# Block with pooling, state-space scan, gated projection and convolved feed-forward

A Trainium2 kernel in Tile, and a series of changes to it. Each change is traced through the code, then its result is given.

The kernel walks 2056 token columns in five sub-blocks: `prep_x` scales and squares each one, splits it into high and low F32R parts and builds a reciprocal RMS row in `rstd`, and `units` multiplies it with blocks of `w_in` as three matmuls per k step. The products leave PSUM through a multiply by `rst[i]`; the state-space branch gathers them in `ut` and stores them to `u_d`, while `s5_load`, `s5_scan` and `s5_out` run as background steps between units. Later stages read DRAM scratch tensors back for the gate and output projection, the convolved up-projection and the down-projection with the final norm. Loads and stores are issued on `nc.sync`, arithmetic is shared among the vector, scalar and GpSimd engines, and matmuls accumulate in small PSUM pools. No semaphore is written by hand: reads and writes of each tile are tracked, and a tile waits for a slot of its tag until an earlier tile has had its last access.

## The inputs

The reference program's inputs, by name, type and shape:

~~~text
x_prompt: float32 [1, 2048, 1024]
x_sample: float32 [8, 1, 1024]
state_s5_re: float32 [1, 8, 32, 64]
state_s5_im: float32 [1, 8, 32, 64]
state_pool: float32 [1, 8, 15, 512]
state_ffn_conv: float32 [1, 8, 2, 5632]
norm_mix_g: float32 [1, 1024]
w_in: float32 [1, 1024, 1024]
s5_a_re: float32 [1, 32, 64]
s5_a_im: float32 [1, 32, 64]
s5_log_dt: float32 [1, 32]
s5_b_re: float32 [1, 32, 64, 16]
s5_b_im: float32 [1, 32, 64, 16]
s5_c_re: float32 [1, 32, 16, 64]
s5_c_im: float32 [1, 32, 16, 64]
s5_d: float32 [1, 512]
s5_w_glu: float32 [1, 512, 512]
pool_w: float32 [1, 4, 128, 128]
pool_scale: float32 [1, 512]
w_out: float32 [1, 1024, 1024]
norm_ffn_g: float32 [1, 1024]
ffn_w_up: float32 [1, 1024, 5632]
ffn_conv_w: float32 [1, 3, 5632]
ffn_conv_b: float32 [1, 5632]
ffn_w_down: float32 [1, 2816, 1024]
norm_final_g: float32 [1024]
~~~

## The kernel

This version passes the check below. Parts that the changes do not touch are left out, as marked.

~~~python
from contextlib import ExitStack
import numpy as np
import concourse.bacc as bacc
import concourse.bass as bass
import concourse.tile as tile
from concourse import mybir
from concourse.bass_utils import run_bass_kernel_spmd
F32 = mybir.dt.float32
F32R = mybir.dt.float32r
I32 = mybir.dt.int32
AF = mybir.ActivationFunctionType
ALU = mybir.AluOpType
AX = mybir.AxisListType
PSUM = bass.MemoryType.PSUM
DRAM = bass.MemoryType.DRAM
D = 1024
SEQ = 2048
NS = 8
TOK = SEQ + NS
G = 32
CH = 16
FF = 2816
NJ = FF // 128
HJ = NJ // 2
O_11, O_21, O_22, O_T1, O_T2, O_T3, O_T4 = range(7)
EPS = 1e-6
KT = D // 128
SUBS = [(0, 512), (512, 512), (1024, 512), (1536, 264), (1800, 256)]
HALVES = [[0, 1], [2, 3, 4]]
CSUBS = [(256 * i, 256) for i in range(6)] + [(1536, 264), (1800, 256)]
PARTS = [[0, 1], [2, 3], [4, 5], [6], [7]]
CW = 264
PLO = ('s3', '22')
UNITS = [(0, 256, 256), (512, 256, 256), (1024, 256, 256), (1536, 264, 256)]
WINDOWS = (2, 4, 8, 16)
C_G1, C_G2, C_GF, C_PS, C_CW, C_CB, C_N = 0, 8, 16, 24, 28, 28 + 132, 28 + 132 + 44
P_BX, P_BXS, P_CL, P_CLS, P_N = 96, 96 + 512, 96 + 1024, 96 + 1536, 96 + 2048
OPW = 400
BGO = 50
XHP = 1
def build(tc, a):
    nc = tc.nc
    V, S, P, T, Y = nc.vector, nc.scalar, nc.gpsimd, nc.tensor, nc.sync
    es = ExitStack()
    with es:
        dram = es.enter_context(tc.tile_pool(name="dram", bufs=1, space=DRAM))
        u_d = [[dram.tile([128, 8, 128], F32, name=f"u_d{m}_{h}") for h in range(2)] for m in range(4)]
        us_d = [dram.tile([128, NS], F32, name=f"us_d{m}") for m in range(4)]
        y_d = [[dram.tile([8, 128, 128], F32, name=f"y_d{m}_{h}") for h in range(2)] for m in range(4)]
        ys_d = [dram.tile([128, NS], F32, name=f"ys_d{m}") for m in range(4)]
        z_d = [dram.tile([4, 128, n], F32, name=f"z_d{i}") for i, (_, n) in enumerate(CSUBS)]
        x1_d = [dram.tile([KT, 128, n], F32, name=f"x1_d{i}") for i, (_, n) in enumerate(CSUBS)]
        xn_d = [dram.tile([KT, 128, n], F32, name=f"xn_d{i}") for i, (_, n) in enumerate(CSUBS)]
        op_d = [dram.tile([7, HJ, 128, n], F32, name=f"op_d{i}") for i, (_, n, _) in enumerate(UNITS)]
        x2_d = [dram.tile([4, 128, n], F32, name=f"x2_d{i}") for i, (_, n) in enumerate(CSUBS)]
        ops_d = [dram.tile([128, 4, OPW], F32, name=f"ops_d{q}") for q in range(8)]
        tab_d = [dram.tile([128, 2, 4, 128], F32, name=f"tab_d{q}") for q in range(8)]
        const = es.enter_context(tc.tile_pool(name="const", bufs=1))
        ones = const.tile([128, 128], F32, name="ones")
        P.memset(ones, 1.0)
        cst = const.tile([128, C_N], F32, name="cst")
        def col(c0, i):
            return cst[:, c0 + i:c0 + i + 1]
        ep = ExitStack()
        psA = ep.enter_context(tc.tile_pool(name="psA", bufs=3, space=PSUM))
        def split(hi, lo, src, eng=None):
            S.copy(out=hi, in_=src)
            (eng or V).tensor_tensor(out=lo, in0=src, in1=hi.bitcast(F32), op=ALU.subtract)
        def split_scaled(hi, lo, src, g):
            S.activation(out=hi, in_=src, func=AF.Copy, scale=g)
            V.scalar_tensor_tensor(out=lo, in0=src, scalar=g, in1=hi.bitcast(F32), op0=ALU.mult, op1=ALU.subtract)
        def mm3(ps, w, r):
            K = len(r)
            for k in range(K):
                wh, wl = w(k)
                rh, rl = r[k]
                T.matmul(ps, lhsT=wh, rhs=rh, start=k == 0, stop=False)
                T.matmul(ps, lhsT=wh, rhs=rl, start=False, stop=False)
                T.matmul(ps, lhsT=wl, rhs=rh, start=False, stop=k == K - 1)
        def load_w(pool, src, kk, tag, eng=None, bufs=None):
            raw = pool.tile([128, kk, 128], F32, tag=tag + "r", name=tag + "r")
            Y.dma_start(out=raw, in_=src)
            hi = pool.tile([128, kk, 128], F32R, tag=tag + "h", name=tag + "h", bufs=bufs)
            lo = pool.tile([128, kk, 128], F32R, tag=tag + "l", name=tag + "l", bufs=bufs)
            split(hi, lo, raw, eng)
            return lambda k: (hi[:, k, :], lo[:, k, :])
        misc = es.enter_context(tc.tile_pool(name="misc", bufs=2))
        psm = [ep.enter_context(tc.tile_pool(name="psM", bufs=1, space=PSUM, reuse_waits="tile"))]
        ident = const.tile([128, 128], F32, name="ident")
        def rstd_bcast(ssum, out, n):
            nb = (n + 127) // 128
            v = misc.tile([128, 8], F32, tag="rs_v", name="rs_v")
            s = misc.tile([128, 8], F32, tag="rs_s", name="rs_s")
            r = misc.tile([128, 8], F32, tag="rs_r", name="rs_r")
# ... lines 95 to 102 left out
            ps = psm[0].tile([128, 512], F32, tag="ms", name="ps_rb")
            for b in range(nb):
                w = min(128, n - b * 128)
                dg = misc.tile([128, 128], F32, tag="rs_d", name="rs_d")
                V.tensor_scalar(out=dg[:, :w], in0=ident[:, :w], scalar1=r[:, b:b + 1], scalar2=None, op0=ALU.mult)
                T.matmul(ps[:, b * 128:b * 128 + w], lhsT=ones, rhs=dg[:, :w], start=True, stop=True)
            S.copy(out=out, in_=ps[:, :n])
        def rstd_from(acc, out, n):
            nb = (n + 127) // 128
            ps = psm[0].tile([128, 512], F32, tag="ms", name="ps_st")
            if n % 128:
                V.memset(ps[:, 0:nb], 1.0)
            for b in range(nb):
                w = min(128, n - b * 128)
                T.matmul(ps[0:w, b:b + 1], lhsT=acc[:, b * 128:b * 128 + w], rhs=ones[:, 0:1], start=True, stop=True)
            rstd_bcast(ps[:, 0:nb], out, n)
        def y_load(ce, i):
            t0, n = CSUBS[i]
            last = i == len(CSUBS) - 1
            npt = n - NS if last else n
            half = t0 // 1024
            c0, ncn = (t0 - half * 1024) // 8, npt // 8
            out = []
            for m in range(4):
                yr = ce.tile([128, CW], F32, tag=f"yr{m}", name="yr")
                yh, yl = (ce.tile([128, CW], F32R, tag=f"y{x}{m}", name=f"y{x}") for x in "hl")
                Y.dma_start(out=yr[:, 0:npt].rearrange("p (t c) -> p t c", t=8),
                            in_=y_d[m][half][:, :, c0:c0 + ncn].rearrange("t p c -> p t c"))
                def nat(t):
                    return t[:, 0:npt].rearrange("p (c t) -> p c t", t=8)
# ... lines 133 to 140 left out
        cA = el.enter_context(tc.tile_pool(name="cA", bufs=1))
        sp = el.enter_context(tc.tile_pool(name="sp", bufs=1, reuse_waits="tile"))
        psW = el.enter_context(tc.tile_pool(name="psW", bufs=1, space=PSUM, side="right"))
        ec = es.enter_context(ExitStack())
        with ExitStack() as er_:
            xp = er_.enter_context(tc.tile_pool(name="xp", bufs=2, side="right"))
            wp = er_.enter_context(tc.tile_pool(name="wp", bufs=2, side="right"))
            exa = ExitStack()
            xpa = exa.enter_context(tc.tile_pool(name="xpa", bufs=1))
            epar = ExitStack()
            par = epar.enter_context(tc.tile_pool(name="par", bufs=1))
            xr = {}
            pair = {}
            rst, wts = {}, {}
            def prep_x(i):
                t0, n = SUBS[i]
                tiles = []
                acc = xp.tile([128, 512], F32, tag="acc", name="acc", bufs=1)
                for k in range(KT):
                    raw = xp.tile([128, 512], F32, tag="xraw", name="xraw", bufs=3)
                    Y.dma_start(out=raw[:, :n], in_=a["xT"][k, :, t0:t0 + n])
                    if i < 4:
                        pool = xp if i % 2 else xpa
                        hi = pool.tile([128, 520], F32R, tag=f"xh{k}", name="xh", bufs=1)
                        lo = pool.tile([128, 520], F32R, tag=f"xl{k}", name="xl", bufs=1)
                        pair[k] = (hi, lo)
                    else:
                        hi, lo = (t[:, SUBS[3][1]:] for t in pair[k])
                    split_scaled(hi[:, :n], lo[:, :n], raw[:, :n], col(C_G1, k))
                    tiles.append((hi[:, :n], lo[:, :n]))
                    if k == 0:
                        S.activation(out=acc[:, :n], in_=raw[:, :n], func=AF.Square)
                    else:
                        sq = xp.tile([128, 512], F32, tag="sq", name="sq")
                        S.activation(out=sq[:, :n], in_=raw[:, :n], func=AF.Square)
                        P.tensor_tensor(out=acc[:, :n], in0=acc[:, :n], in1=sq[:, :n], op=ALU.add)
                xr[i] = tiles
                if i == 0:
                    Y.dma_start(out=ident, in_=a["ident"])
                if i < 4:
                    rs = pair["rs"] = xp.tile([128, 520], F32, tag="rstd", name="rstd", bufs=2)
                else:
                    rs = pair["rs"][:, SUBS[3][1]:]
                rstd_from(acc[:, :n], rs[:, :n], n)
                rst[i] = rs
            Y.dma_start(out=cst, in_=a["cst"])
            wts[0] = load_w(wp, a["w_in"][0], KT, "w")
# ... lines 188 to 190 left out
            def double(tab, ta, n, wc, w2, ng):
                sh = [128, 2, ng, n]
                wcb = wc.unsqueeze(1).unsqueeze(3).to_broadcast(sh)
                old, new = tab[:, :, :, 0:n], tab[:, :, :, n:2 * n]
                for h in range(2):
                    V.tensor_tensor(out=ta[:, h, :, 0:n], in0=old[:, 1 - h], in1=w2[:, h].unsqueeze(2).to_broadcast([128, ng, n]), op=ALU.mult)
                V.tensor_tensor(out=new, in0=old, in1=wcb, op=ALU.mult)
                V.tensor_tensor(out=new, in0=new, in1=ta[:, :, :, 0:n], op=ALU.add)
            def s5_params(par, tmp):
                prm = tmp.tile([128, P_CL], F32, name="prm")
                Y.dma_start(out=prm, in_=a["s5p"][:, 0:P_CL])
                cl = par.tile([128, 2, G, CH], F32, name="cl")
                Y.dma_start(out=cl.rearrange("p i g h -> p (i g h)"), in_=a["s5p"][:, P_CL:P_N])
                sg = cA.tile([128, 1], F32, name="sg")
                Y.dma_start(out=sg, in_=a["sg"])
                dd = par.tile([16, G], F32, name="dd")
# ... lines 207 to 209 left out
                def new(ring=False):
                    if ring:
                        return tmp.tile([128, 32], F32, name="qr", tag="qr", bufs=4)
                    cnt[0] += 1
                    return tmp.tile([128, 32], F32, name=f"q{cnt[0]}", tag=f"q{cnt[0]}")
                def tt(x, y, op, ring=False):
                    o = new(ring)
                    V.tensor_tensor(out=o, in0=x, in1=y, op=op)
                    return o
                def ts(x, m, b, op0=ALU.mult, op1=ALU.add, ring=False):
                    o = new(ring)
                    V.tensor_scalar(out=o, in0=x, scalar1=m, scalar2=b, op0=op0, op1=op1)
                    return o
                def stt(x, m, y, op0=ALU.mult, op1=ALU.add):
                    o = new()
                    V.scalar_tensor_tensor(out=o, in0=x, scalar=m, in1=y, op0=op0, op1=op1)
                    return o
                def rnd(x, m):
                    t = ts(x, m, 12582912.0, ring=True)
                    return ts(t, 1.0, -12582912.0)
                def poly(x, cs):
                    p = ts(x, cs[0], cs[1], ring=True)
                    for c in cs[2:]:
                        p = tt(p, x, ALU.mult, ring=True)
                        p = ts(p, 1.0, c, ring=True)
                    return p
                def exp(x):
                    x = ts(x, 88.0, -87.0, ALU.min, ALU.max)
                    k = rnd(x, 1.4426950408889634)
                    r = stt(k, -0.693359375, x)
                    r = stt(k, 2.12194440054690583e-4, r)
                    p = poly(r, [1 / 5040., 1 / 720., 1 / 120., 1 / 24., 1 / 6., 0.5, 1.0, 1.0])
                    e = ts(k, 127.0, 8388608.0, ALU.add, ALU.mult, ring=True)
                    ei = tmp.tile([128, 32], I32, name="ei")
                    V.tensor_copy(out=ei, in_=e)
                    return tt(p, ei.bitcast(F32), ALU.mult)
                dt = exp(ld)
                er = exp(tt(dt, ar, ALU.mult))
                PH = tmp.tile([128, 9, G], F32, name="PH")
# ... lines 249 to 252 left out
                k9, r9, o9, s9, a9, b9 = (tmp.tile(W9, F32, name=f"n{x}") for x in "krosab")
                q9 = tmp.tile(W9, F32, name="nq")
                c9 = par.tile(W9, F32, name="nc")
                def ts9(o, x, m, b, op0=ALU.mult, op1=ALU.add):
                    V.tensor_scalar(out=o, in0=x, scalar1=m, scalar2=b, op0=op0, op1=op1)
                def st9(o, x, m, y, op0=ALU.mult, op1=ALU.add):
                    V.scalar_tensor_tensor(out=o, in0=x, scalar=m, in1=y, op0=op0, op1=op1)
                def rnd9(o, x, m):
                    ts9(o, x, m, 12582912.0)
                    ts9(o, o, 1.0, -12582912.0)
                def poly9(o, x, cs):
                    ts9(o, x, cs[0], cs[1])
                    for c_ in cs[2:]:
                        V.tensor_tensor(out=o, in0=o, in1=x, op=ALU.mult)
                        ts9(o, o, 1.0, c_)
# ... lines 268 to 292 left out
                w2 = par.tile([128, 8, 2, G], F32, name="w2")
                V.tensor_scalar(out=w2[:, :, 0, :], in0=q9[:, 1:9, :], scalar1=-1.0, scalar2=None, op0=ALU.mult)
                V.tensor_copy(out=w2[:, :, 1, :], in_=q9[:, 1:9, :])
                tab0 = par.tile([128, 2, G, 8], F32, name="tab0")
                ta0 = tmp.tile([128, 2, G, 4], F32, name="ta0")
# ... lines 298 to 302 left out
                PR = par.tile([128, 9, G], F32, name="PR")
                PI = par.tile([128, 9, G], F32, name="PI")
# ... lines 305 to 308 left out
                t4 = tmp.tile([128, 4, G], F32, name="t4")
                def cm(o, n, x):
                    xr_, xi_ = PR[:, 1:1 + n, :], PI[:, 1:1 + n, :]
                    yr = PR[:, x:x + 1, :].to_broadcast([128, n, G])
                    yi = PI[:, x:x + 1, :].to_broadcast([128, n, G])
                    V.tensor_tensor(out=t4[:, :n], in0=xi_, in1=yi, op=ALU.mult)
                    V.tensor_tensor(out=PR[:, o:o + n, :], in0=xr_, in1=yr, op=ALU.mult)
                    V.tensor_tensor(out=PR[:, o:o + n, :], in0=PR[:, o:o + n, :], in1=t4[:, :n], op=ALU.subtract)
                    V.tensor_tensor(out=t4[:, :n], in0=xi_, in1=yr, op=ALU.mult)
                    V.tensor_tensor(out=PI[:, o:o + n, :], in0=xr_, in1=yi, op=ALU.mult)
                    V.tensor_tensor(out=PI[:, o:o + n, :], in0=PI[:, o:o + n, :], in1=t4[:, :n], op=ALU.add)
# ... lines 320 to 322 left out
                RR = par.tile([128, 8, G], F32, name="RR")
                RI = par.tile([128, 8, G], F32, name="RI")
# ... lines 325 to 329 left out
                m8 = tt(m4, m4, ALU.mult)
                den = tt(tt(ar, ar, ALU.mult, True), tt(ai, ai, ALU.mult, True), ALU.add)
                inv = new()
                V.reciprocal(out=inv, in_=den)
                e1 = ts(PR[:, 1, :], 1.0, -1.0)
                ei_ = PI[:, 1, :]
                qr = tt(tt(tt(e1, ar, ALU.mult, True), tt(ei_, ai, ALU.mult, True), ALU.add, True), inv, ALU.mult)
                qi = tt(tt(tt(ei_, ar, ALU.mult, True), tt(e1, ai, ALU.mult, True), ALU.subtract, True), inv, ALU.mult)
                def p3(c0):
                    return prm[:, c0:c0 + 512].rearrange("p (g h) -> p g h", h=CH)
                def b3(x):
                    return x.unsqueeze(2).to_broadcast([128, G, CH])
                X, XS = p3(P_BX), p3(P_BXS)
                V.tensor_scalar(out=XS, in0=XS, scalar1=sg, scalar2=None, op0=ALU.mult)
                CL, CLS = cl[:, 0], cl[:, 1]
                V.tensor_scalar(out=CL, in0=CL, scalar1=sg, scalar2=-1.0, op0=ALU.mult, op1=ALU.mult)
                BX = par.tile([128, G, CH], F32, name="BX")
                BXS = par.tile([128, G, CH], F32, name="BXS")
                tb = tmp.tile([128, G, CH], F32, name="tb")
# ... lines 349 to 354 left out
                keep = cA.tile([128, 5, G], F32, name="keep")
# ... lines 356 to 360 left out
            def s5_build(qd):
# ... lines 362 to 365 left out
                ops = sp.tile([128, 4, OPW], F32, tag="ops", name="ops", bufs=2)
                M1t = pool.tile([128, 4, CH, 8], F32, tag="M1", name="M1")
                M1 = M1t.rearrange("p g h s -> p g s h")
                tm = pool.tile([128, 4, 9, CH], F32, tag="tm", name="tm")
                def rep(x, n):
                    return x[:, gs, :].unsqueeze(2).to_broadcast([128, 4, n, CH])
                def pw(x, n):
                    return x[:, 0:n, gs].rearrange("p t g -> p g t").unsqueeze(3).to_broadcast([128, 4, n, CH])
# ... lines 374 to 376 left out
                Z = ops[:, :, 256:400].rearrange("p g (t h) -> p g t h", h=CH)
# ... lines 378 to 381 left out
                kt = pool.tile([16, 4, 128], F32, tag="kt", name="kt")
                ps = psm[0].tile([128, 4, 128], F32, tag="ms", name="ps_tr")
                for i in range(4):
                    T.transpose(out=ps[:, i, :], in_=M1t[:, i].rearrange("p h s -> p (h s)"), identity=ident)
                S.copy(out=ops[:, :, 0:128], in_=ps)
                pk = psm[0].tile([128, 4, 128], F32, tag="ms", name="ps_kt")
                for i in range(4):
                    T.matmul(pk[0:16, i, :], lhsT=q["BX"][:, g0 + i, :], rhs=ops[:, i, 256:384], start=True, stop=True)
                S.copy(out=kt, in_=pk[0:16])
                dg = pool.tile([16, 4, CH], F32, tag="dg", name="dg")
                V.tensor_tensor(out=dg, in0=ident[0:16, 0:16].unsqueeze(1).to_broadcast([16, 4, CH]),
                                in1=q["dd"][:, gs].unsqueeze(2).to_broadcast([16, 4, CH]), op=ALU.mult)
                V.tensor_tensor(out=kt[:, :, 0:CH], in0=kt[:, :, 0:CH], in1=dg, op=ALU.add)
# ... lines 395 to 397 left out
                tab = sp.tile([128, 2, 4, 128], F32, tag="tab", name="tab", bufs=2)
                ta = pool.tile([128, 2, 4, 64], F32, tag="ta", name="ta")
# ... lines 400 to 404 left out
            hs = cA.tile([128, 2, G, NS], F32, name="hs")
            Y.dma_start(out=hs, in_=a["s5h"])
            bus = cA.tile([128, G, NS], F32, name="bus")
            hcar = cA.tile([128, G], F32, name="hcar")
            gcar = cA.tile([128, G], F32, name="gcar")
            def s5_load(half, qd):
                m, r0 = qd // 2, (qd % 2) * 64
                U = sp.tile([128, 4, 144], F32, tag="U", name="U", bufs=2)
# ... lines 413 to 422 left out
                ops = sp.tile([128, 4, OPW], F32, tag="ops", name="opsl", bufs=2)
                Y.dma_start(out=ops, in_=ops_d[qd])
                tab = sp.tile([128, 2, 4, 128], F32, tag="tab", name="tabl", bufs=2)
                Y.dma_start(out=tab, in_=tab_d[qd])
                lds[half, qd] = [U, ops, tab]
            def v4(x):
                return x.rearrange("p (b j) c -> p b j c", j=2)
            def s5_scan(half, qd):
                U, ops, tab = lds[half, qd]
                n = 128 if half == 0 else 136
                gq = slice(qd * 4, qd * 4 + 4)
                gi = sp.tile([128, 4], F32, tag="gi", name="gi")
                if half == 1:
                    wc, wsn = pwr["w7"]
                    x2 = sp.tile([128, 4], F32, tag="gx2", name="gx2")
# ... lines 438 to 441 left out
                w = psW.tile([128, 2, 512], F32, tag="W", name="psw")
                for i in range(4):
                    T.matmul(w[:, i // 2, (i % 2) * 136:(i % 2) * 136 + n], lhsT=ops[:, i, 0:128], rhs=U[:, i, 8:8 + n],
                             start=True, stop=True)
                w4 = w[:, :, 0:272].rearrange("p b (j c) -> p b j c", c=136)
                wv = w4[:, :, :, 0:128]
                C, Sg = v4(tab[:, 0]), v4(tab[:, 1])
                t1 = sp.tile([128, 4, 128], F32, tag="t1", name="t1")
                t2 = sp.tile([128, 4, 128], F32, tag="t2", name="t2")
# ... lines 451 to 456 left out
                gsn = sp.tile([128, 4, 128], F32, tag="gsn", name="gsn")
                for i in range(4):
                    g = qd * 4 + i
                    V.tensor_tensor_scan(out=gsn[:, i, :], data0=pwr["m8"][:, g:g + 1].to_broadcast([128, 128]), data1=t1[:, i, :],
                                         initial=0.0 if half == 0 else gi[:, i:i + 1], op0=ALU.mult, op1=ALU.add)
                if half == 0:
                    P.tensor_copy(out=gcar[:, gq], in_=gsn[:, :, 127])
# ... lines 464 to 467 left out
                H = sp.tile([128, 4, 137], F32, tag="H", name="H", bufs=2)
                V.tensor_tensor(out=H[:, :, 9:137], in0=t1, in1=t2, op=ALU.subtract)
                if half == 0:
                    P.memset(H[:, :, 8:9], 0.0)
                else:
                    P.tensor_copy(out=H[:, :, 0:8], in_=hs[:, 0, gq, :])
                    P.tensor_copy(out=H[:, :, 8], in_=hcar[:, gq])
                P.tensor_copy(out=hcar[:, gq], in_=H[:, :, 136])
                lds[half, qd].append(H)
            def s5_out(half, qd):
                U, ops, tab, H = lds.pop((half, qd))
                m, r0 = qd // 2, (qd % 2) * 64
                n = 128 if half == 0 else 136
                o = 136 - n
                yg = sp.tile([128, 4, 136], F32, tag="yg", name="yg", bufs=1)
                yps = psW.tile([128, 2, 512], F32, tag="Yp", name="psy")
                for i in range(4):
                    yo = yps[:, i // 2, (i % 2) * 136:(i % 2) * 136 + n]
                    T.matmul(yo, lhsT=ops[:, i, 128:256], rhs=U[:, i, o:136], start=True, stop=False)
                    T.matmul(yo, lhsT=ops[:, i, 272:400], rhs=H[:, i, o:136], start=False, stop=True)
                S.activation(out=v4(yg[:, :, 0:n]), in_=yps[:, :, 0:272].rearrange("p b (j c) -> p b j c", c=136)[:, :, :, 0:n], func=AF.Gelu)
                Y.dma_start(out=y_d[m][half][:, r0:r0 + 64].rearrange("t (h g) c -> t h g c", h=16), in_=yg[:, :, n - 128:n])
                if half == 1:
                    Y.dma_start(out=ys_d[m][r0:r0 + 64].rearrange("(h g) n -> h g n", h=16), in_=yg[0:16, :, 0:8])
            vcar = cA.tile([128, 4, 16], F32, name="vcar")
            P.memset(vcar, 0.0)
            icn = cA.tile([128, 4, 16], F32, name="icn")
            Y.dma_start(out=icn, in_=a["icn"])
            pw_ = cA.tile([128, 4, 128], F32, name="pw_")
            Y.dma_start(out=pw_, in_=a["pool_w"].rearrange("g c d -> c g d"))
            def pool_path(i, m, ps):
                t0, n = SUBS[i]
                rs = rst[i]
                w = WINDOWS[m]
                vt = vp.tile([128, 16 + 512], F32, tag="vt", name="vt", bufs=2)
                P.tensor_copy(out=vt[:, 0:16], in_=vcar[:, m, :])
                V.tensor_tensor(out=vt[:, 16:16 + n], in0=ps[:, :n], in1=rs[:, :n], op=ALU.mult)
                P.tensor_copy(out=vcar[:, m, :], in_=vt[:, n:n + 16])
                cur = vt
                for lv in range(m + 1):
                    d = 1 << lv
                    nx = vp.tile([128, 16 + 512], F32, tag=f"ws{lv % 2}", name="wsum", bufs=1)
# ... lines 510 to 512 left out
                pl = vp.tile([128, 512], F32, tag="pl", name="pl", bufs=2)
# ... lines 514 to 518 left out
                if i == len(SUBS) - 1:
# ... lines 520 to 522 left out
                    st = vp.tile([128, NS, 15], F32, tag="st", name="st", bufs=1)
                    Y.dma_start(out=st, in_=a["s_pool"][m])
                    sm = vp.tile([128, NS], F32, tag="sm", name="sm", bufs=1)
# ... lines 526 to 528 left out
                    so = vp.tile([128, NS, 15], F32, tag="so", name="so", bufs=1)
# ... lines 530 to 533 left out
            def pool_z(i, m, pl):
                t0, n = SUBS[i]
                pz = psA.tile([128, 512], F32, tag="mm", name="ps_z")
                T.matmul(pz[:, :n], lhsT=pw_[:, m, :], rhs=pl[:, :n], start=True, stop=True)
                zt = vp.tile([128, 512], F32, tag="zt", name="zt", bufs=2)
                S.activation(out=zt[:, :n], in_=pz[:, :n], func=AF.Copy, scale=col(C_PS, m))
                o = 0
                for c in PARTS[i]:
                    w = CSUBS[c][1]
                    Y.dma_start(out=z_d[c][m], in_=zt[:, o:o + w])
                    o += w
            uts = {}
            later = []
            def unit(half, m, i, wt):
                t0, n = SUBS[i]
                ps = psA.tile([128, 512], F32, tag="mm", name="ps_in")
                mm3(ps[:, :n], wt, xr[i])
# ... lines 551 to 554 left out
                if i == HALVES[half][0]:
                    uts[m] = xp.tile([128, 8, 128], F32, tag="ut", name="ut", bufs=2)
                ut = uts[m]
                last = i == len(SUBS) - 1
                npt = n - NS if last else n
                c0 = (t0 - half * 1024) // 8
                V.tensor_tensor(out=ut[:, :, c0:c0 + npt // 8].rearrange("p s c -> p c s"),
                                in0=ps[:, 0:npt].rearrange("p (c s) -> p c s", s=8),
                                in1=rst[i][:, 0:npt].rearrange("p (c s) -> p c s", s=8), op=ALU.mult)
                if last:
                    us = xp.tile([128, NS], F32, tag="us", name="us", bufs=2)
                    V.tensor_tensor(out=us, in0=ps[:, npt:n], in1=rst[i][:, npt:n], op=ALU.mult)
                    Y.dma_start(out=us_d[m], in_=us)
                if i == HALVES[half][-1]:
                    Y.dma_start(out=u_d[m][half], in_=ut)
            def flush():
                todo, later[:] = later[:], []
                for f in todo:
                    f()
            def units(half, ms, subs=None, k=1):
                for m in ms:
                    if m not in wts:
                        wts[m] = load_w(wp, a["w_in"][m], KT, "w", P if half or m > 1 else V)
                for i in subs or HALVES[half]:
                    for m in ms:
                        todo, later[:] = later[:], []
                        unit(half, m, i, wts[m])
                        for f in todo:
                            f()
                        for _ in range(k):
                            back()
                if subs is None or subs[-1] == HALVES[half][-1]:
                    for m in ms:
                        del wts[m]
            bg = []
            def back():
                if bg:
                    p = tc.cur_priority
                    tc.cur_priority = p + BGO
                    bg.pop(0)()
                    tc.cur_priority = p
            def s5_queue(half):
                out = []
                for q in range(10):
                    if q < 8:
                        out.append(lambda q=q: s5_load(half, q))
                    if 1 <= q < 9:
                        out.append(lambda q=q - 1: s5_scan(half, q))
                    if 2 <= q:
                        out.append(lambda q=q - 2: s5_out(half, q))
                return out
            wts[1] = load_w(wp, a["w_in"][1], KT, "w")
# ... lines 607 to 609 left out
            with tc.tile_pool(name="tmp", bufs=1) as tmp:
                s5_params(par, tmp)
            units(0, (2,))
            vp = er_.enter_context(tc.tile_pool(name="vp", bufs=1, side="right"))
# ... lines 614 to 635 left out
            ce = ec.enter_context(tc.tile_pool(name="ce", bufs=1, reuse_waits="tile"))
            wg = []
            for e in range(4):
                raw = xp.tile([128, 4, 128], F32, tag="xraw", name="wgr", bufs=3)
                Y.dma_start(out=raw, in_=a["w_glu"][e])
                hi, lo = (ce.tile([128, 4, 128], F32R, name=f"wg{e}{x}") for x in "hl")
# ... lines 642 to 647 left out
        def s5_end():
# ... lines 649 to 651 left out
            sn = cA.tile([128, G, NS], F32, name="sn")
            sw = cA.tile([128, G], F32, name="sw")
# ... lines 654 to 659 left out
        if True:
            cw = ec.enter_context(tc.tile_pool(name="cw", bufs=1, side="right", reuse_waits="tile"))
            c2 = ec.enter_context(tc.tile_pool(name="c2", bufs=1, side="right", reuse_waits="tile"))
            ecr = ExitStack()
            cr = ecr.enter_context(tc.tile_pool(name="cr", bufs=2, side="right", reuse_waits="tile"))
            def res_w(src, kk, tag, eng):
                raw = cr.tile([128, kk, 128], F32, tag="wr", name=tag + "r")
                Y.dma_start(out=raw, in_=src)
                hi = cw.tile([128, kk, 128], F32R, name=f"{tag}h")
                lo = cw.tile([128, kk, 128], F32R, name=f"{tag}l")
                split(hi, lo, raw, eng)
                return lambda k: (hi[:, k, :], lo[:, k, :])
            def ct(tag, dt=F32, bufs=1, pool=None):
                return (pool or c2).tile([128, CW], dt, tag=tag, name=tag, bufs=bufs)
            def gate_in(i, y):
                t0, n = CSUBS[i]
                last = i == len(CSUBS) - 1
                npt = n - NS if last else n
                g = []
                for e in range(4):
# ... lines 680 to 684 left out
                for e in range(4):
                    ps = psA.tile([128, 512], F32, tag="mm", name="ps_g")
# ... lines 687 to 698 left out
            def out_proj(i, g):
                t0, n = CSUBS[i]
                acc = ct("acc")
                x1 = c2.tile([128, KT, CW], F32, tag="x1", name="x1", bufs=2)
                for d in range(KT):
                    xt = ct("xt", bufs=2)
                    Y.dma_start(out=xt[:, :n], in_=a["xT"][d, :, t0:t0 + n])
                    ps = psA.tile([128, 512], F32, tag="mm", name="ps_o")
                    mm3(ps[:, :n], lambda k: wo[d]((k + 4) % 8), g)
                    V.tensor_tensor(out=x1[:, d, :n], in0=ps[:, :n], in1=xt[:, :n], op=ALU.add)
                    if d == 0:
                        S.activation(out=acc[:, :n], in_=x1[:, d, :n], func=AF.Square)
                    else:
                        sq = ct("sq", bufs=2)
                        S.activation(out=sq[:, :n], in_=x1[:, d, :n], func=AF.Square)
# ... lines 714 to 716 left out
                Y.dma_start(out=x1_d[i].rearrange("k p n -> p k n"), in_=x1[:, :, :n])
                rs = ct("rs")
                rstd_from(acc[:, :n], rs[:, :n], n)
                for d in range(KT):
                    V.scalar_tensor_tensor(out=x1[:, d, :n], in0=x1[:, d, :n], scalar=col(C_G2, d), in1=rs[:, :n],
                                           op0=ALU.mult, op1=ALU.mult)
                Y.dma_start(out=xn_d[i].rearrange("k p n -> p k n"), in_=x1[:, :, :n])
            wo = []
            for d in range(8):
                wo.append(res_w(a["w_out"][d], KT, f"wo{d}", P if d % 2 else V))
            ecr.close()
            for i in range(len(CSUBS)):
                g = gate_in(i, y_load(ce, i) if i else y0)
                back()
                out_proj(i, g)
# ... lines 732 to 736 left out
        with ExitStack() as eb:
            rp = eb.enter_context(tc.tile_pool(name="rp", bufs=10, reuse_waits="tile"))
            ha = eb.enter_context(tc.tile_pool(name="ha", bufs=1, reuse_waits="tile"))
            hp = eb.enter_context(tc.tile_pool(name="hp", bufs=1, reuse_waits="tile"))
            b2 = eb.enter_context(tc.tile_pool(name="b2", bufs=2, side="right", reuse_waits="tile"))
            psB = [eb.enter_context(tc.tile_pool(name=f"psB{s_}", bufs=4, space=PSUM, side=s_, reuse_waits="tile"))
                   for s_ in ("right", "left")]
            def raw_tile():
                return rp.tile([128, 2 * 264], F32, tag="raw", name="raw")
            def tap(k, j):
                return cst[:, C_CW + k * 44 + j:C_CW + k * 44 + j + 1]
# ... lines 748 to 754 left out
                def cb(c0):
                    return cst[:, c0:c0 + 44].unsqueeze(2).to_broadcast([128, 2 * NJ, NS])
# ... lines 757 to 761 left out
            def prep_h(i, s):
                _, n, n2 = UNITS[i]
                ops = {}
                for o in ("11", "t2", "t1", "t3", "21", "22", "t4"):
                    ops[o] = [(hp if s else b2 if o == "t4" else ha).tile([128, 4, 264 if s else 256], F32R, tag=f"b{o}{x}{s}",
                                                                         name=f"b{o}{x}{s}", bufs=1)[:, :, :n] for x in "hl"]
                for q in range(2):
                    def ld(c, k0, m):
                        r = raw_tile()[:, 0:2 * n].rearrange("p (k c) -> p k c", k=2)
                        if m < n:
                            P.memset(r[:, :, m:n], 0.0)
                        Y.dma_start(out=r[:, :, :m], in_=xn_d[c][k0:k0 + 2].rearrange("k p n -> p k n"))
                        return r
                    def sp2(o, src):
                        hi, lo = ops[o]
                        split(hi[:, 2 * q:2 * q + 2], lo[:, 2 * q:2 * q + 2], src, P if o in ("t3", "t4") else V)
                    def sub(x, y, eng):
                        r = raw_tile()[:, 0:2 * n].rearrange("p (k c) -> p k c", k=2)
                        eng.tensor_tensor(out=r, in0=x, in1=y, op=ALU.subtract)
                        return r
# ... lines 782 to 797 left out
            def prep_w(j):
# ... lines 799 to 804 left out
                def spw(o, src):
                    hi = b2.tile([128, 4, 128], F32R, tag="wh", name="wh", bufs=8)
                    lo = b2.tile([128, 4, 128], F32R, tag="wl", name="wl", bufs=8)
                    src = src.rearrange("p (k m) -> p k m", k=4)
                    split(hi, lo, src, P if o in PLO else V)
                    ops[o] = (hi, lo)
                def comb(x, y, op):
                    r = raw_tile()[:, 0:512]
                    P.tensor_tensor(out=r, in0=x, in1=y, op=op)
                    return r
# ... lines 815 to 827 left out
            def sub2(o, x, y):
                P.tensor_tensor(out=o, in0=x, in1=y, op=ALU.subtract)
            def unit_up(j, i, W, H):
                t0, n, n2 = UNITS[i]
                last = i == len(UNITS) - 1
                N = n + n2
                npt = N - NS if last else N
                hg, hv = (b2.tile([128, 2 + 520], F32, tag=f"hup{x}", name="hup") for x in "gv")
                for h, jj in ((hg, j), (hv, NJ + j)):
                    P.tensor_copy(out=h[:, 0:2], in_=hcr[:, jj, :])
                u2, u4 = (b2.tile([128, 264], F32, tag=t, name=t) for t in ("u2", "u4"))
                def prod(w, h):
                    ps = psB[w in ("12", "s4", "22")].tile([128, 512], F32, tag="mm", name="ps_u")[:, :n]
                    (wh, wl), (hh, hl) = W[w], H[h]
                    for k in range(4):
                        T.matmul(ps, lhsT=wh[:, k], rhs=hh[:, k], start=k == 0, stop=False)
                        T.matmul(ps, lhsT=wh[:, k], rhs=hl[:, k], start=False, stop=False)
                        T.matmul(ps, lhsT=wl[:, k], rhs=hh[:, k], start=False, stop=k == 3)
                    return ps
                def cp(ps, tag):
                    t = b2.tile([128, 264], F32, tag=tag, name=tag, bufs=2 if tag == "p1" else 1)[:, :n]
                    S.copy(out=t, in_=ps)
                    return t
                def add(eng, o, x, y, op=ALU.add):
                    m = o.shape[-1]
                    eng.tensor_tensor(out=o, in0=x[:, :m], in1=y[:, :m], op=op)
# ... lines 854 to 865 left out
                for h, jj in ((hg, j), (hv, NJ + j)):
                    t = b2.tile([128, 528], F32, tag="cv" + str(len(cv)), name="cv", bufs=2 if cv else 4)
# ... lines 868 to 873 left out
                    if last:
# ... lines 875 to 877 left out
                        P.tensor_copy(out=hsn[:, jj, :], in_=h[:, 2 + npt:2 + N])
                    else:
                        P.tensor_copy(out=hcr[:, jj, :], in_=h[:, N:N + 2])
                S.activation(out=cv[0][:, :N], in_=cv[0][:, :N], func=AF.Gelu)
# ... lines 882 to 890 left out
                tt = b2.tile([128, 4, 264], F32, tag="tt", name="tt", bufs=1)
# ... lines 892 to 898 left out
            for ps_ in range(2):
                H = [prep_h(2 * ps_, 0)]
                W = prep_w(0)
                H.append(prep_h(2 * ps_ + 1, 1))
                if ps_ == 0:
                    hps = b2.tile([128, 2 * NJ, 2], F32, bufs=1, name="hps")
                    hsn = b2.tile([128, 2 * NJ, NS], F32, bufs=1, name="hsn")
                    hcr = b2.tile([128, 2 * NJ, 2], F32, bufs=1, name="hcr")
                    P.memset(hcr, 0.0)
                    base = b2.tile([128, 2 * NJ, NS], F32, bufs=1, name="base")
                    sample_base()
                for j in (x + y for x in range(HJ) for y in (0, HJ)):
                    if j:
                        W = prep_w(j)
# ... lines 913 to 916 left out
        with ExitStack() as ed:
            dA = ed.enter_context(tc.tile_pool(name="dA", bufs=2, reuse_waits="tile"))
            dB = ed.enter_context(tc.tile_pool(name="dB", bufs=2, reuse_waits="tile"))
            d2 = ed.enter_context(tc.tile_pool(name="d2", bufs=2, side="right", reuse_waits="tile"))
            psD = [ed.enter_context(tc.tile_pool(name="psD0", bufs=4, space=PSUM, side="right", reuse_waits="tile")),
                   ed.enter_context(tc.tile_pool(name="psD1", bufs=3, space=PSUM, reuse_waits="tile"))]
            psm[0] = ed.enter_context(tc.tile_pool(name="psM2", bufs=1, space=PSUM, reuse_waits="tile"))
            turn = {}
            def ring(tag, shape, dt, na, nb):
                k = turn[tag] = turn.get(tag, -1) + 1
                first = k % (na + nb) < na
                return (dA if first else dB).tile(shape, dt, tag=tag, name=tag, bufs=na if first else nb)
            def weights(op, p):
                def ld(blk):
                    r = ring("wr", [128, HJ * 128], F32, 3, 1)
                    Y.dma_start(out=r, in_=a["w_dn"][blk, p])
                    return r
                def comb(x, y, o):
                    P.tensor_tensor(out=x, in0=x, in1=y, op=o)
                if isinstance(op, int):
                    r = ld(op)
                else:
                    r = ld(op[0][0])
                    for blk, o in op[1:]:
                        comb(r, ld(blk), o)
                hi, lo = (ring(x, [128, HJ, 128], F32R, 1, 4) for x in ("wh", "wl"))
                split(hi, lo, r.rearrange("p (k m) -> p k m", k=HJ))
                return hi, lo
            def acts(op, i):
                n = UNITS[i][1]
                out = []
                for k0, k1 in ((0, 6), (6, HJ)):
                    K = k1 - k0
# ... lines 950 to 957 left out
            VU = [d2.tile([128, 4, 264], F32, tag=f"V{i}", name="V", bufs=1) for i in range(4)]
            U4 = [d2.tile([128, 4, 264], F32, tag=f"U{i}", name="U", bufs=1) for i in range(4)]
            ssq = [d2.tile([128, 264], F32, tag=f"ss{c}", name="ss", bufs=1) for c in range(8)]
            def residual(c, d, x):
                n = CSUBS[c][1]
                xt = d2.tile([128, 264], F32, tag="xt", name="xt1")[:, :n]
                Y.dma_start(out=xt, in_=x1_d[c][d])
                P.tensor_tensor(out=x, in0=x, in1=xt, op=ALU.add)
                if d == 0:
                    S.activation(out=ssq[c][:, :n], in_=x, func=AF.Square)
                else:
                    sq = d2.tile([128, 264], F32, tag="sq", name="sq")[:, :n]
                    S.activation(out=sq, in_=x, func=AF.Square)
                    P.tensor_tensor(out=ssq[c][:, :n], in0=ssq[c][:, :n], in1=sq, op=ALU.add)
            def final(c, top):
                t0, n = CSUBS[c]
                rs = d2.tile([128, 264], F32, tag="rs", name="rs")
                rstd_from(ssq[c][:, :n], rs[:, :n], n)
                low = d2.tile([128, 4, 264], F32, tag="low", name="low")
# ... lines 977 to 987 left out
            for name, wop, bop in steps:
                W = {}
                for i, (t0, n, n2) in enumerate(UNITS):
# ... lines 991 to 994 left out
                    for p in range(4):
# ... lines 996 to 998 left out
                        ps = psD[turn["ps"] % 7 > 3].tile([128, 512], F32, tag="mm", name="ps_d")[:, :n]
# ... lines 1000 to 1004 left out
                        elif name in ("p2", "p3"):
                            c = 2 * i + (name == "p3")
                            m = CSUBS[c][1]
                            x = d2.tile([128, 264], F32, tag="xo", name="xo")[:, :m]
# ... lines 1009 to 1026 left out
def _tile_w(w, kk):
    k, m = w.shape
    return np.ascontiguousarray(w.reshape(kk, 128, m // 128, 128).transpose(2, 1, 0, 3))
def _cols(v):
    return v.reshape(-1, 128).T
# ... lines 1032 to 1047 left out
    def dup(v):
        return np.concatenate([v, v], axis=0)
# ... lines 1050 to 1065 left out
OUTS = {
# ... lines 1067 to 1082 left out
def kernel(**inputs):
    arrays = layout(inputs)
    nc = bacc.Bacc("TRN2", target_bir_lowering=False, num_devices=1)
    aps = {k: nc.dram_tensor(k, v.shape, mybir.dt.from_np(v.dtype), kind="ExternalInput").ap() for k, v in arrays.items()}
    for k, s in OUTS.items():
        aps[k] = nc.dram_tensor("out_" + k, s, F32, kind="ExternalOutput").ap()
    with tile.TileContext(nc, schedule_with_timeline_sim=True) as tc:
        build(tc, aps)
    r = run_bass_kernel_spmd(nc, [arrays], core_ids=[0]).results[0]
    return unlayout({k: r["out_" + k] for k in OUTS})
~~~

## The check

Each version is built for the chip and then run in the instruction-level simulator with its race detector on. The run must end, and the outputs must be finite and agree with the reference within bounds. A version can fail by a data race (a PSUM bank conflict among them), a semaphore race, a deadlock, NaN or inf, wrong values, a read of memory that it has not written, or a refusal by the build. The simulator fills memory that was never written with NaN and refuses most reads of bytes that still belong to an earlier tile. Tile gives a tile its slot at its first write; tiles of one tag take their slots in the order in which the code first writes them, while other ready work may be reordered; a deadlock over slots is found when the kernel is built.

## Change 1, to the kernel above

~~~diff
--- before.py
+++ after.py
@@ -184,7 +184,6 @@
                 rstd_from(acc[:, :n], rs[:, :n], n)
                 rst[i] = rs
             Y.dma_start(out=cst, in_=a["cst"])
-            wts[0] = load_w(wp, a["w_in"][0], KT, "w")
             prep_x(0)
             pwr = {}
             lds = {}
~~~

The load of `a["w_in"][0]` ahead of `prep_x(0)` is removed, which leaves that load to the `if m not in wts` branch in `units`. Two things are to be checked: whether `wts[0]` is filled before any `unit` call reads it, and whether the two-slot `wr`, `wh` and `wl` tags of `wp` can be granted with the `w_in[1]` load written first.

The printed call `unit(half, m, i, wts[m])` stands in `units`, after a loop over `ms` that runs `wts[m] = load_w(wp, a["w_in"][m], KT, "w", P if half or m > 1 else V)` under `if m not in wts:`. For half 0 and m = 0 the engine is V, which is also what `(eng or V)` gave the removed load. `prep_x(0)`, which followed the removed line, uses no weights. Key 0 is therefore filled before `unit` reads it, and the matmuls of `mm3` wait for both writes of `split`.

Each `load_w` call writes one tile of `wr`, one of `wh` and one of `wl`, and `wp` gives each tag two slots. The code order is now `w_in[1]`, then `w_in[0]`. They are the first and second tiles of each tag, so both take empty slots and wait for no release. The two slots then hold exactly the pair that half 0 needs for m = 0 and 1. Each `wr` frees after its `split`, each `wh` and `wl` after its own last matmul. No wait closes on itself, and no tag of `wp` grows.

Verdict: it passes the check.

Result: the version passed the check.

## Change 2, on top of change 1

~~~diff
--- before.py
+++ after.py
@@ -151,7 +151,7 @@
             par = epar.enter_context(tc.tile_pool(name="par", bufs=1))
             xr = {}
             pair = {}
-            rst, wts = {}, {}
+            rst = {}
             def prep_x(i):
                 t0, n = SUBS[i]
                 tiles = []
@@ -175,12 +175,7 @@
                         S.activation(out=sq[:, :n], in_=raw[:, :n], func=AF.Square)
                         P.tensor_tensor(out=acc[:, :n], in0=acc[:, :n], in1=sq[:, :n], op=ALU.add)
                 xr[i] = tiles
-                if i == 0:
-                    Y.dma_start(out=ident, in_=a["ident"])
-                if i < 4:
-                    rs = pair["rs"] = xp.tile([128, 520], F32, tag="rstd", name="rstd", bufs=2)
-                else:
-                    rs = pair["rs"][:, SUBS[3][1]:]
+                rs = xp.tile([128, 512], F32, tag="rstd", name="rstd", bufs=2)
                 rstd_from(acc[:, :n], rs[:, :n], n)
                 rst[i] = rs
             Y.dma_start(out=cst, in_=a["cst"])
@@ -585,6 +580,7 @@
                 if subs is None or subs[-1] == HALVES[half][-1]:
                     for m in ms:
                         del wts[m]
+            wts = {}
             bg = []
             def back():
                 if bg:
~~~

The `ident` DMA in `prep_x` is removed, each `prep_x` call gets its own `[128, 512]` `rstd` tile from two buffers, and `wts = {}` moves below `units`. Two things are to be checked: whether `ident` is written before `rstd_bcast` and the transposes read it, and whether `rst[2]` has its last read before `rst[4]` needs that `rstd` slot.

The removed `Y.dma_start(out=ident, in_=a["ident"])` stood in `prep_x` ahead of `rstd_from`. `rstd_bcast` still reads `in0=ident[:, :w]`, and `s5_build` still passes `identity=ident`. These reads lose their producer, a fault of its own. Slots are granted in the build.

`rstd` has two slots and now five tiles. Those of i = 0 and 1 give way to 2 and 3, and the tile of 4 needs a slot of 2 or 3. `unit` reads `rst[i]` while writing `ut`, also a two-slot tag: in half 1 a `ut` opens at i == 2 and is released after `Y.dma_start(out=u_d[m][half], in_=ut)` at i == 4. `u_d` has four m per half, so a third `ut` is needed.

The circle closes. `S.copy(out=out, in_=ps[:, :n])` for i = 4 waits for `rst[2]` or `rst[3]`; both wait for the third m; its multiply waits for a `ut` slot; both held `ut` tiles wait for i == 4, which reads `rst[4]`. `ps_rb` meanwhile keeps the one `ms` slot. The build deadlocks.

Verdict: it deadlocks.

Result: the version deadlocked.

~~~text
DeadlockException: Deadlock detected!
Tile st_3186 (needed by I-3187, InstDMACopy from kernel.py::518) is waiting for a slot of tag 'st' (without tag= or offset=, a tile's tag is its name) of pool 'vp' (bufs=1); all of that tag's slots are held by st_2894.
Tile sm_2896 (needed by I-2897, InstTensorReduce from kernel.py::520) is waiting for a slot of tag 'sm' (without tag= or offset=, a tile's tag is its name) of pool 'vp' (bufs=1); all of that tag's slots are held by sm_2758.
Tile so_2900 (needed by I-2901, InstTensorCopy from kernel.py::524) is waiting for a slot of tag 'so' (without tag= or offset=, a tile's tag is its name) of pool 'vp' (bufs=1); all of that tag's slots are held by so_2762.
[cut]
~~~

## Change 3, to the kernel above

~~~diff
--- before.py
+++ after.py
@@ -151,7 +151,7 @@
             par = epar.enter_context(tc.tile_pool(name="par", bufs=1))
             xr = {}
             pair = {}
-            rst, wts = {}, {}
+            rst = {}
             def prep_x(i):
                 t0, n = SUBS[i]
                 tiles = []
@@ -175,16 +175,10 @@
                         S.activation(out=sq[:, :n], in_=raw[:, :n], func=AF.Square)
                         P.tensor_tensor(out=acc[:, :n], in0=acc[:, :n], in1=sq[:, :n], op=ALU.add)
                 xr[i] = tiles
-                if i == 0:
-                    Y.dma_start(out=ident, in_=a["ident"])
-                if i < 4:
-                    rs = pair["rs"] = xp.tile([128, 520], F32, tag="rstd", name="rstd", bufs=2)
-                else:
-                    rs = pair["rs"][:, SUBS[3][1]:]
+                rs = xp.tile([128, 512], F32, tag="rstd", name="rstd", bufs=2)
                 rstd_from(acc[:, :n], rs[:, :n], n)
                 rst[i] = rs
             Y.dma_start(out=cst, in_=a["cst"])
-            wts[0] = load_w(wp, a["w_in"][0], KT, "w")
             prep_x(0)
             pwr = {}
             lds = {}
@@ -586,6 +580,7 @@
                 if subs is None or subs[-1] == HALVES[half][-1]:
                     for m in ms:
                         del wts[m]
+            wts = {}
             bg = []
             def back():
                 if bg:
@@ -603,6 +598,8 @@
                     if 2 <= q:
                         out.append(lambda q=q - 2: s5_out(half, q))
                 return out
+            wts[0] = load_w(wp, a["w_in"][0], KT, "w")
+            Y.dma_start(out=ident, in_=a["ident"])
             wts[1] = load_w(wp, a["w_in"][1], KT, "w")
             units(0, (0, 1), [0])
             prep_x(1)
~~~

The `ident` DMA and the `w_in[0]` load move to just before the `w_in[1]` load, `wts = {}` moves below `units`, and each `prep_x` call takes its own `rstd` tile. Two things are to be checked: whether `ident` is written before `rstd_bcast` reads it within `prep_x(0)`, and whether `rst[2]` has its last read before `rst[4]` needs that `rstd` slot.

`prep_x(0)` runs `rstd_from` on 512 columns, so `rstd_bcast` makes four passes that read `in0=ident[:, :w]`. The `ident` DMA now stands after that call, in front of the `w_in[1]` load. Tracking makes the later DMA wait for those reads, so they would meet unwritten bytes, which the simulator fills with NaN. That fault needs a run, and the build comes before it.

The `rstd` tag has `bufs=2`, and every call writes its own tile: 0 and 1, then 2 and 3 in their slots, then 4, which needs a slot of 2 or 3. In half 1 a `ut`, likewise from two buffers, opens at i == 2, takes products scaled by `rst[2]`, `rst[3]` and `rst[4]`, and is stored at i == 4. Four m pass through `u_d`.

With two `ut` tiles open, the third m cannot do its i == 2 multiply. `rst[2]` and `rst[3]` therefore stay held, and the `S.copy` that would write `rst[4]` gets no slot. Without `rst[4]` neither open `ut` reaches its store. The stalled copy pins `ps_rb` in the single `ms` slot, and unread `ps_in` tiles pin `mm` slots. Slot granting deadlocks.

Verdict: it deadlocks.

Result: the version deadlocked.

~~~text
DeadlockException: Deadlock detected!
Tile st_3187 (needed by I-3188, InstDMACopy from kernel.py::518) is waiting for a slot of tag 'st' (without tag= or offset=, a tile's tag is its name) of pool 'vp' (bufs=1); all of that tag's slots are held by st_2895.
Tile sm_2897 (needed by I-2898, InstTensorReduce from kernel.py::520) is waiting for a slot of tag 'sm' (without tag= or offset=, a tile's tag is its name) of pool 'vp' (bufs=1); all of that tag's slots are held by sm_2759.
Tile so_2901 (needed by I-2902, InstTensorCopy from kernel.py::524) is waiting for a slot of tag 'so' (without tag= or offset=, a tile's tag is its name) of pool 'vp' (bufs=1); all of that tag's slots are held by so_2763.
[cut]
~~~

## Change 4, to the kernel above

~~~diff
--- before.py
+++ after.py
@@ -175,12 +175,7 @@
                         S.activation(out=sq[:, :n], in_=raw[:, :n], func=AF.Square)
                         P.tensor_tensor(out=acc[:, :n], in0=acc[:, :n], in1=sq[:, :n], op=ALU.add)
                 xr[i] = tiles
-                if i == 0:
-                    Y.dma_start(out=ident, in_=a["ident"])
-                if i < 4:
-                    rs = pair["rs"] = xp.tile([128, 520], F32, tag="rstd", name="rstd", bufs=2)
-                else:
-                    rs = pair["rs"][:, SUBS[3][1]:]
+                rs = xp.tile([128, 512], F32, tag="rstd", name="rstd", bufs=2)
                 rstd_from(acc[:, :n], rs[:, :n], n)
                 rst[i] = rs
             Y.dma_start(out=cst, in_=a["cst"])
~~~

In `prep_x` the `ident` DMA is removed, and every call, including the one for `i == 4`, now takes a `[128, 512]` `rstd` tile from two buffers. Two things are to be checked: whether `ident` is written before `rstd_bcast` and the transposes read it, and whether `rst[2]` has its last read before `rst[4]` needs that `rstd` slot.

Under `if i == 0:` the diff deletes the DMA into `ident`. Its readers remain, among them the `V.tensor_scalar` in `rstd_bcast`, once per 128 columns, and four `T.transpose` calls in each `s5_build`. Their operand has lost its fill. That is a second fault; a circle over slots is found when the kernel is built.

The deleted `rs = pair["rs"][:, SUBS[3][1]:]` put i == 4 into columns 264 to 519 of the tile of i == 3. Now i == 4 writes a fifth `rstd` tile into a tag of two, whose slots belong to `rst[2]` and `rst[3]`. `unit` reads both for every m of `u_d` in half 1, while filling a `ut` that it opens at i == 2 and stores at i == 4. `ut` also has two slots, against four m in `u_d`.

So the copy into `rst[4]` waits for the third m to finish with `rst[2]` or `rst[3]`. The third m waits for a `ut`. Both `ut` tiles wait for their i == 4 multiply, and that waits for `rst[4]`. `ps_rb` holds the only `ms` slot throughout, so any later transposes stop too. The build deadlocks.

Verdict: it deadlocks.

Result: the version deadlocked.

~~~text
DeadlockException: Deadlock detected!
Tile st_3186 (needed by I-3187, InstDMACopy from kernel.py::519) is waiting for a slot of tag 'st' (without tag= or offset=, a tile's tag is its name) of pool 'vp' (bufs=1); all of that tag's slots are held by st_2894.
Tile sm_2896 (needed by I-2897, InstTensorReduce from kernel.py::521) is waiting for a slot of tag 'sm' (without tag= or offset=, a tile's tag is its name) of pool 'vp' (bufs=1); all of that tag's slots are held by sm_2758.
Tile so_2900 (needed by I-2901, InstTensorCopy from kernel.py::525) is waiting for a slot of tag 'so' (without tag= or offset=, a tile's tag is its name) of pool 'vp' (bufs=1); all of that tag's slots are held by so_2762.
[cut]
~~~

## Change 5, to the kernel above

~~~diff
--- before.py
+++ after.py
@@ -586,6 +586,7 @@
                 if subs is None or subs[-1] == HALVES[half][-1]:
                     for m in ms:
                         del wts[m]
+            wts = {}
             bg = []
             def back():
                 if bg:
@@ -603,6 +604,8 @@
                     if 2 <= q:
                         out.append(lambda q=q - 2: s5_out(half, q))
                 return out
+            wts[0] = load_w(wp, a["w_in"][0], KT, "w")
+            Y.dma_start(out=ident, in_=a["ident"])
             wts[1] = load_w(wp, a["w_in"][1], KT, "w")
             units(0, (0, 1), [0])
             prep_x(1)
~~~

`wts` is rebound to an empty dictionary below `units`, and a second `w_in[0]` load and a second `ident` DMA are added before the `w_in[1]` load. Two things are to be checked: whether the first `w_in[0]` tiles in `wp` release their slots for the third load, and whether the second `ident` DMA is ordered against the reads of `ident` around it.

`units` looks up `wts` when it is called, so after `wts = {}` no matmul reads the first load's tiles. Their accesses all lie in `load_w`: the raw tile is read by `S.copy` and by the V subtraction, `hi` is read by that subtraction, and `lo` is written by it. Each slot frees after the last access, so all three come free once that subtraction ends. The second load takes the other slot of each tag, and the third, `w_in[1]`, takes the freed one. No `unit` has to run first.

The first `ident` DMA precedes `rstd_from` in `prep_x(0)`, where 512 columns give four reads of `ident`. The second follows them and precedes the reads of `prep_x(1)`. The Trainium skill, page "DMA: Bandwidth & Descriptors", says that sharing a queue does not order two DMAs' writes. Both name one tracked tile, however: the second waits for the first's completion and for the four reads, and later reads wait for the second. Those four reads need nothing from it, and both DMAs copy the same `a["ident"]`, so values stay equal.

Verdict: it passes the check.

Result: the version passed the check.

## Change 6, on top of change 5

~~~diff
--- before.py
+++ after.py
@@ -151,7 +151,7 @@
             par = epar.enter_context(tc.tile_pool(name="par", bufs=1))
             xr = {}
             pair = {}
-            rst, wts = {}, {}
+            rst = {}
             def prep_x(i):
                 t0, n = SUBS[i]
                 tiles = []
@@ -184,7 +184,6 @@
                 rstd_from(acc[:, :n], rs[:, :n], n)
                 rst[i] = rs
             Y.dma_start(out=cst, in_=a["cst"])
-            wts[0] = load_w(wp, a["w_in"][0], KT, "w")
             prep_x(0)
             pwr = {}
             lds = {}
~~~

The early creation of `wts` and the first `w_in[0]` load are removed, leaving the `wts = {}` and the load that stand below `units`. Two things are to be checked: whether nothing uses `wts` before the remaining `wts = {}` binds it, and whether the remaining load fills `wts[0]` and gets its `wp` slots before `units(0, (0, 1), [0])` reads it.

`prep_x` keeps its results in `xr`, `pair` and `rst`, and `rst = {}` still stands above it, so the call `prep_x(0)` does not touch `wts`. The body of `units` does name `wts`, but a name in a function body is looked up when the function is called. `wts = {}` stands directly below that body. The assignments of `wts[0]` and `wts[1]` come next, and only then `units(0, (0, 1), [0])`. The name is bound before the call.

`wts[0] = load_w(wp, a["w_in"][0], KT, "w")` now writes the first tile of `wr`, `wh` and `wl`, and the load of `w_in[1]` the second. With two slots per tag both are granted without a release. `units` finds keys 0 and 1 present and loads nothing more. It passes `wts[0]` to `unit`, whose `mm3` issues 8 × 3 = 24 matmuls on `hi` and `lo`, each ordered behind the writes of `split`. Since `subs[-1]` is 0 and `HALVES[0][-1]` is 1, both keys survive this call. `ident` is still filled in `prep_x(0)` before `rstd_from` reads it.

Verdict: it passes the check.

Result: the version passed the check.
